# A change to a kernel

A Trainium2 kernel in raw Bass. Each change is traced through the code before it is run; then its result is given, and at the end why.

## The inputs

From the reference program:

~~~python
D_MODEL = 1024
BATCH = 1
SEQ = 512
DEPTH = 2
N_MIXERS = 2
PLE_DIM = 256
ATT_HEADS = 16
ATT_HEAD_DIM = 64
ATT_WIDTH = ATT_HEADS * ATT_HEAD_DIM
QUERY_BLOCK = 128
REC_HEADS = 8
REC_KEY_DIM = 128
REC_VAL_DIM = 128
REC_WIDTH = REC_HEADS * REC_KEY_DIM
REC_VWIDTH = REC_HEADS * REC_VAL_DIM
CHUNK = 64
N_ATT_LAYERS = (DEPTH + 1) // 2
N_REC_LAYERS = DEPTH // 2
EPS = 1e-6
DEPTH_2 = 1
HEAD_DIM = 64
N_HEADS_A = 8
N_HEADS_B = 8
WIDTH_A = N_HEADS_A * HEAD_DIM
WIDTH_B = N_HEADS_B * HEAD_DIM
ROPE_DIM = HEAD_DIM // 4
ROPE_THETA = 500000.0
IDX_HEADS = 8
IDX_DIM = 64
TOPK_MAX = 256
BLOCK_Q = 128
D_FF = 4 * D_MODEL
IN_SPLITS = (WIDTH_A, WIDTH_A, WIDTH_A,
             WIDTH_B, WIDTH_B, WIDTH_B,
             IDX_HEADS * IDX_DIM, IDX_DIM,
             IDX_HEADS,
             D_MODEL, D_MODEL)
IN_COLS = sum(IN_SPLITS)
_drawn_inputs = setup_inputs
def setup_inputs(seed=0):
    out = dict(first_inputs(seed))
    for name, value in second_inputs(seed + 1).items():
        if name != "x":
            out[name + "_2"] = value
    return out
def setup_inputs(seed=0):
    import zlib
    import numpy as np
    out = dict(_drawn_inputs(seed))
    spreads = {}
    factors = {'b_ada_2': 4.807, 'g_post_mix_2': 3.677, 'g_pre_ffn_2': 3.712, 'g_post_ffn_2': 3.82}
    for name, (base, spread) in spreads.items():
        noise = np.random.default_rng([zlib.crc32(name.encode()), seed]).standard_normal(out[name].shape)
        drawn = base * np.exp(spread * noise) if base else spread * noise
        out[name] = __import__('jax').numpy.asarray(drawn.astype(out[name].dtype))
    for name, factor in factors.items():
        out[name] = (out[name] * factor).astype(out[name].dtype)
    return out
~~~

## The kernel

This version passes the check below. Parts that the changes do not touch are left out, as marked.

~~~python
from contextlib import ExitStack
import numpy as np
import concourse.bass as bass
from concourse import mybir
P = 128
T = 512
TT = T // P
D = 1024
KT = D // P
G = 512
HD = 64
NEG = -3.0e38
# ... lines 13 to 15 left out
STK_UNIT = [(0, 0), (1, 0), (2, 0), (2, 256)]
STK_COLS = [512, 384, 384]
GATE_A = [3, 7, 0, 4, 1, 5, 2, 6]
# ... lines 19 to 25 stand in the diff
ALU = mybir.AluOpType
# ... lines 27 to 40 stand in the diff
for _name, *_use in STAGES:
# ... lines 42 to 47 stand in the diff
    def mark(self, ins):
        self.n += 1
# ... lines 50 to 52 left out
    def after(self, ins):
        self.mark(ins)
        self.wait()
def build(nc, a):
    ctx = ExitStack()
    with ctx:
        def sb(name, shape, dt=F32):
            return ctx.enter_context(nc.sbuf_tensor(name, shape, dt))
# ... lines 61 to 64 left out
        d_at = nc.sbuf_base
        slot["D"] = sb("slot_D", [P, 4096])
        feat = {x: slot[x][:, :].rearrange("p (k t) -> p k t", k=KT) for x in "ABCD"}
        tok = {x: slot[x][:, :].rearrange("p (t d) -> p t d", t=TT) for x in "ABCD"}
        xh, xl = sb("xh", [P, KT, T], F32R), sb("xl", [P, KT, T], F32R)
        y_at = nc.sbuf_base
        yh = sb("yh", [P, KT, T], F32R)
        yl_at = nc.sbuf_base
        yl = sb("yl", [P, KT, T], F32R)
        wk = nc.alloc_sbuf_tensor_at("work_hi", [P, KT, T], F32, offset=y_at)
        wl = nc.alloc_sbuf_tensor_at("work_lo", [P, KT, T], F32, offset=yl_at)
# ... lines 76 to 81 left out
        ev = sb("ev", [P, 4, T])
        grow = sb("gain_row", [P, D])
        mask = sb("causal_mask", [P, T])
        ident = sb("ident", [P, P])
# ... lines 86 to 88 left out
        lbc = sb("lb_cols", [P, 6, KT])
        stat = sb("stat", [P, 64])
# ... lines 91 to 96 stand in the diff
        rope = [slot["D"][:, 2048:2560], slot["D"][:, 2560:3072]]
        rope_t = slot["D"][:, 3200:3264].rearrange("p (a t f) -> p a t f", a=2, t=TT)
# ... lines 99 to 105 stand in the diff
        stk_sp = [[feat["A"][:, 3 * e + u, :] for u in range(3)] for e in range(2)]
        stk_at = [[feat["A"][:, 6, :], feat["A"][:, 7, :], slot["C"][:, 0:G]],
                  [slot["C"][:, j * D:j * D + G] for j in (1, 2, 3)]]
        isc = slot["A"][:, 2048:3328]
# ... lines 110 to 112 left out
            return wk[:, 6 + tile, :] if tile < 2 else feat["A"][:, tile - 2, :]
        r_f2 = wk[:, 0:4, :].rearrange("p a (b c) -> p (a b) c", b=2)
        r_tree = wl[:, 0:4, :].rearrange("p a (b c) -> p (a b) c", b=2)
# ... lines 116 to 128 stand in the diff
        bank_full, bank_free = sem("bank_full"), sem("bank_free")
        ev_free, hi_done = sem("ev_free"), sem("hi_done")
# ... lines 131 to 133 left out
        S = {}
        def sg(name):
            if name not in S:
                S[name] = sem(name)
            return S[name]
# ... lines 139 to 235 left out
        def _(pe):
# ... lines 237 to 267 left out
            def groups(name, count, kinds, skip=0, **kw):
                n0, c0 = BASE[name][0] + 4 * skip, BASE[name][1] + 2 * skip
                for g in range(count):
                    group(n0 + 4 * g, c0 + 2 * g, kinds, **kw)
            def transposes(name, src, ready, tiles=KT, skip=0):
                n0 = BASE[name][0]
                pe.wait_ge(*ready)
                for k in range(tiles):
                    n = n0 + k
                    pe.wait_ge(bank_free, n + 1)
                    for t in range(TT):
                        tr = pe.transpose(bank(n)[:, t * P:t * P + P], src[:, t, k * P:k * P + P], ident[:, :])
                    tr.then_inc(bank_full, 1)
            def split_of(name):
                return ev_free, BASE[name][2] + 4
            def beside(x, tile, k):
                c = BASE[x][1] + tile // 2
                cut = slice(tile % 2 * P, tile % 2 * P + P)
                if k == 0:
                    pe.wait_ge(sg(x + "_free"), tile + 1)
                    pe.wait_ge(w_ready, c + 3)
                w_h, w_l = beside_h[c % 2][:, k, cut], beside_l[c % 2][:, k, cut]
                pe.matmul(ps[:, 7, :], w_h, xh[:, k, :], start=k == 0, stop=False)
                pe.matmul(ps[:, 7, :], w_h, xl[:, k, :], start=False, stop=False)
                mm = pe.matmul(ps[:, 7, :], w_l, xh[:, k, :], start=False, stop=k == 7)
                if k == 7:
                    mm.then_inc(sg(x + "_full"), 1)
                    if tile % 2:
# ... lines 296 to 347 stand in the diff
                    mm = pe.matmul(ps[:, 7, 4 * n + c:4 * n + c + 1], ada_acc[n][:, c * P:c * P + P],
                                   one[:, :], start=True, stop=True)
            mm.then_inc(sg("ada_sum"), 1)
            pe.wait_ge(sg("fl_split"), 1)
            for t in range(TT):
                for k in range(KT):
# ... lines 354 to 356 left out
                    mm = pe.matmul(ps[:, 0, 16 * t:16 * t + 16], xl[:, k, cut], wsm_h[:, k, 0:16], start=False, stop=k == KT - 1)
            mm.then_inc(sg("fl_full"), 1)
            pe.wait_ge(sg("fl_rows"), 1)
# ... lines 360 to 370 stand in the diff
                pe.wait_ge(ev_free, BASE[f"pt{l}"][2] + 6)
                for n in range(2):
# ... lines 373 to 380 left out
            pe.sem_inc(sg("rec_full"), 2)
            pe.wait_ge(sg("f_ready"), KT)
# ... lines 383 to 441 left out
            for t in range(TT):
                for k in range(KT):
# ... lines 444 to 447 left out
                    mm = pe.matmul(o, xl[:, k, cut], wsm_h[:, k, :], start=False, stop=k == KT - 1)
            mm.then_inc(sg("ki_full"), 1)
            pe.wait_ge(sg("ki_rows"), 1)
            for t in range(TT):
                mm = pe.transpose(ps[:, 1, t * P:t * P + P], ev[:, 1, t * P:t * P + P], ident[:, :])
            mm.then_inc(sg("ki_turned"), 1)
            pe.wait_ge(sg("ki_ready"), 1)
            for q in range(TT):
                kw = (q + 1) * P
                for hh in range(8):
                    b = 8 * q + hh
                    hs = slice(HD * (hh % 2), HD * (hh % 2) + HD)
# ... lines 460 to 462 left out
                              start=True, stop=True).then_inc(sg("idx_full"), 1)
            pe.wait_ge(sg("idx_relu"), 32)
# ... lines 465 to 475 stand in the diff
            pe.wait_ge(sg("tri_in"), 16)
            for i in range(4):
# ... lines 478 to 499 stand in the diff
                                           stk_sp[e][u][:, o:o + (TT - j2) * P], start=False, stop=j2 == TT - 1)
                        if j < 3:
                            mm.then_inc(sg("stk_r"), 1)
                for unit in range(11, 16):
# ... lines 504 to 518 stand in the diff
            for g in range(4):
                group(n0 + 4 * g, c0 + g, True, act_h=yh, act_l=yl, a0=4 * (g % 2), chunks=1)
            groups("out2", 2, False, ready=(sg("merged"), 0))
            def rows_of(name, col):
                n0 = BASE[name][0]
                for b in range(2):
                    pe.wait_ge(bank_free, n0 + b + 1)
                    for k in range(4):
                        c = modc[:, col + 4 * b + k:col + 4 * b + k + 1]
                        mm = pe.matmul(bank(n0 + b)[:, k * P:k * P + P], c.broadcast_to([P, P]), ident[:, :],
                                       start=True, stop=True)
                    mm.then_inc(bank_full, 1)
# ... lines 531 to 545 left out
        def _(act):
# ... lines 547 to 557 left out
            def high_after(name, d=0):
                high(BASE[name][1] + d + 2)
# ... lines 560 to 572 left out
            def turned_with_gain(name, gains, bias=None, tiles=KT):
                n0, _, u0, _ = BASE[name]
                for k in range(tiles):
                    if gains is None:
                        empty_to_ev(n0 + k, u0 + k)
                    else:
                        empty_to_ev(n0 + k, u0 + k, ACT.Identity, scale=gains[:, k:k + 1],
                                    bias=0.0 if bias is None else bias[:, k:k + 1])
# ... lines 581 to 583 left out
            def empty_groups(name, count, dst, skip=0, **kw):
                for g in range(count):
                    high_after(name, skip // 2 + 2 * g)
                    empty_all(name, 4, lambda m: dst(4 * g + m), skip=skip + 4 * g, **kw)
                    high_after(name, skip // 2 + 2 * g + 1)
            def gated(name, gate, **gain):
                n0, _, u0, _ = BASE[name]
                for m in range(8):
                    act.activation(gate(m), gate(m), ACT.Silu).then_inc(sg(name + "_silu"), 1)
                    empty_to_ev(n0 + m, u0 + m, **gain)
            def token_dst(x, g=0):
                return lambda m: tok[x][:, m % 4, (m // 4 + g) * G:(m // 4 + g) * G + G]
            def emptied_with_squares(l, n0):
                for t in range(TT):
                    empty(n0 + t, token_dst("B", 1)(t))
                    square(f"post{l}", t, tok["B"], tok["D"], bank_free, n0 + t + 9)
            def out_and_ple(l):
                act.dma_start(tok_p, a["p"][l, 0].rearrange("(t p) d -> p t d", p=P)).then_inc(sg(f"p_in{l}"), 16)
                act.dma_start(grow[:, :], a["norm_post"][l].partition_broadcast(P)).then_inc(sg(f"grow{l}"), 16)
                empty_groups(f"outa{l}", 1, token_dst("B"))
                turned_with_gain(f"pt{l}", None, tiles=2)
                high_after(f"outb{l}")
# ... lines 606 to 621 left out
                square(f"norm{l + 1}", 3, h, tok["B"], sg(f"pg{l}_h"), 8)
                root(f"norm{l + 1}")
# ... lines 624 to 651 stand in the diff
            high(1)
            act.wait_ge(const_in, 16 * CONSTS)
            act.activation(stat[:, 40:48], stat[:, 32:40], ACT.Silu).then_inc(sg("c_silu"), 1)
            root("norm0")
            turned_with_gain("norm0", gcol[:, 0, :])
# ... lines 657 to 663 stand in the diff
            A.n += 1
# ... lines 665 to 672 stand in the diff
            turned_with_gain("norm1", gcol[:, 1, :])
            empty_groups("qfi1", 2, lambda m: feat["A"][:, m, :])
# ... lines 675 to 681 left out
            act.sem_inc(sg("g1_free"), 1)
            act.wait_ge(sg("f_ready"), KT)
            act.dma_start(ev[:, 0:2, :], a["c_levels"].rearrange("p (a s) -> p a s", a=2)).then_inc(sg("level_in"), 16)
            for i in range(4):
# ... lines 686 to 688 left out
                for e in range(2):
                    act.wait_ge(sg("kd_turned"), 2 * i + (e + 1))
                    act.activation(r_kt[e], ps[:, 3 + e, 0:384], ACT.Copy).then_inc(sg("kd_copied"), 1)
# ... lines 692 to 732 left out
            empty_groups("b2", 1, lambda m: feat["D"][:, m, :], scale=HD ** -0.5)
            empty_groups("b2", 1, lambda m: feat["D"][:, 4 + m, :], skip=4)
# ... lines 735 to 766 stand in the diff
            for g in range(4):
                for m in range(4):
# ... lines 769 to 777 left out
            empty_groups("out2", 1, token_dst("B"))
# ... lines 779 to 810 left out
        def _(dve):
# ... lines 812 to 822 left out
            def split_all(name, dst, tiles=KT, first=0):
                n0, _, u0, s0 = BASE[name]
                for k in range(tiles):
                    split(n0 + k, u0 + k, s0 + k, dst, first + k)
# ... lines 827 to 834 left out
                    dve.tensor_scalar(tok["D"][:, t, :], h[:, t, :], stat[:, 12 + t:13 + t], None, ALU.mult)\
                       .then_inc(sg(name + "_xn"), 1)
            def post(l, last=None):
# ... lines 838 to 841 left out
                    V.after(dve.tensor_tensor(grow[:, :], grow[:, :], slot["C"][:, 0:D], ALU.mult))
                for t in range(TT):
# ... lines 844 to 846 left out
                    dve.tensor_tensor(h[:, t, :], h[:, t, :], y, ALU.add).then_inc(last or sg(f"post{l}"), 1)
            def gated(name, gate):
                n0, _, u0, s0 = BASE[name]
                for m in range(8):
                    dve.wait_ge(sg(name + "_silu"), m + 1)
                    dve.wait_ge(bank_free, n0 + m + 9)
                    e = ev[:, (u0 + m) % 4, :]
                    V.after(dve.tensor_tensor(e, e, gate(m), ALU.mult))
                    split_tile(e, s0 + m, Y, m).then_inc(ev_free, 1)
            def out_and_ple(l):
# ... lines 857 to 861 left out
                for m in range(8):
                    n, t = divmod(m, 4)
                    dve.wait_ge(bank_free, n0 + m + 9)
                    e = ev[:, (u0 + m) % 4, :]
                    hh = h[:, t, n * G:n * G + G]
                    V.after(dve.tensor_tensor(e, e, tok["A"][:, t, n * G:n * G + G], ALU.mult))
# ... lines 868 to 901 stand in the diff
                for n in range(12):
                    acc = ada_acc[n]
                    for c in (2 * n, 2 * n + 1):
# ... lines 905 to 912 left out
                        dve.sem_inc(sg("ada_used"), 1)
                    dve.sem_inc(sg("ada_acc"), 1)
                dve.wait_ge(sg("ada_sum"), 1)
                V.after(dve.tensor_tensor(modc[:, :], modc[:, :], ps[:, 7, 0:48], ALU.add))
                for g, c in ((2, 8), (3, 32)):
                    dve.scalar_tensor_tensor(out=gcol[:, g, :], in0=modc[:, c:c + 8], scalar=1.0, in1=gcol[:, g, :],
                                             op0=ALU.add, op1=ALU.mult).then_inc(sg("gains2"), 1)
# ... lines 920 to 922 left out
            dve.tensor_tensor(lbc[:, 4, :], lbc[:, 1, :], lbc[:, 2, :], ALU.subtract).then_inc(sg("lb_sub"), 1)
# ... lines 924 to 929 left out
            dve.sem_inc(sg("fl_split"), 1)
# ... lines 931 to 936 left out
            dve.sem_inc(sg("fl_rows"), 1)
            dve.wait_ge(sg("fl_turned"), 1)
            C5, C6, C7 = (feat["D"][:, k, :] for k in (5, 6, 7))
# ... lines 940 to 943 left out
            dve.sem_inc(sg("fl_x"), 1)
            dve.wait_ge(sg("fl_ln"), 1)
            V.after(dve.tensor_scalar(C7, C7, 0.0, None, ALU.min))
            V.after(dve.tensor_tensor(C7, C7, C5, ALU.subtract))
# ... lines 948 to 960 stand in the diff
            V.after(dve.reciprocal(lbc[:, 1, :], lbc[:, 0, :]))
# ... lines 962 to 971 left out
            for m in range(8):
                dve.wait_ge(bank_free, n0 + 8 + m + 9)
                e = ev[:, (u0 + m) % 4, :]
                V.mark(dve.tensor_scalar(feat["B"][:, m, :], e, lbc[:, 0, m:m + 1], lbc[:, 1, m:m + 1], ALU.mult, ALU.add))
                V.after(dve.tensor_scalar(feat["C"][:, m, :], e, lbc[:, 5, m:m + 1], lbc[:, 0, m:m + 1], ALU.mult, ALU.add))
                dve.sem_inc(ev_free, 1)
# ... lines 978 to 993 left out
                        V.after(dve.tensor_tensor(q_[e], q_[e], feat["B"][:, 2 * i + e, :], ALU.mult))
# ... lines 995 to 1084 left out
            for q in range(TT):
                kw = (q + 1) * P
                strip = isc[:, KOFF[q]:KOFF[q] + kw]
                for hh in range(8):
# ... lines 1089 to 1094 left out
                    dve.sem_inc(sg("idx_acc"), 1)
# ... lines 1096 to 1098 left out
            for q in range(1, TT):
                kw = (q + 1) * P
                strip, w, e = isc[:, KOFF[q]:KOFF[q] + kw], tw[:, 0:kw], eq[:, 0:kw]
# ... lines 1102 to 1109 left out
                V.after(dve.tensor_scalar(stat[:, 25:26], stat[:, 24:25], -1.0, float(TOPK), ALU.mult, ALU.add))
                V.after(dve.tensor_tensor_scan(strip, e, e, 0.0, ALU.add, ALU.bypass))
# ... lines 1112 to 1120 stand in the diff
                return x.rearrange("p (a c) -> p a c", a=2)[:, :, 0:P] if u == 2 else x[:, 0:P].unsqueeze(1)
            def each(mask_, u):
                return mask_.unsqueeze(1).broadcast_to([P, 2 if u == 2 else 1, P])
# ... lines 1124 to 1148 stand in the diff
            n0, _, u0, s0 = BASE["merge2"]
            for g in range(4):
                for m in range(4):
                    k = 4 * (g // 2) + m
                    dve.wait_ge(bank_free, n0 + 4 * g + m + 9)
                    dve.wait_ge(sg("gates"), KT + (k + 1 if g % 2 else 4 * (g // 2)))
# ... lines 1155 to 1158 left out
                        V.after(dve.tensor_tensor(e, e, feat["D"][:, GATE_B[k], :], ALU.mult))
# ... lines 1160 to 1162 left out
                    dve.sem_inc(ev_free, 1)
# ... lines 1164 to 1193 left out
    sel = np.zeros((P, 16), np.float32)
# ... lines 1195 to 1234 left out
~~~

## The check

Each version is built for the chip and then run in the instruction-level simulator with its race detector on. The run must end, and the outputs must be finite and agree with the reference within bounds. A version can fail by a data race, a semaphore race, a deadlock, NaN or inf, wrong values, a read of memory that it has not written, or a refusal by the build. The simulator fills memory that was never written with NaN and refuses most reads of bytes that still belong to an earlier tile.

## Change 1, to the kernel above

~~~diff
--- before.py
+++ after.py
@@ -19,7 +19,6 @@
 GATE_B = [3, 7, 0, 4, 1, 5, 2, 6]
 TREE = {4: 0, 8: 128, 16: 192, 32: 224, 64: 240, 128: 248}
 KOFF = [0, 128, 384, 768]
-SPREAD = {2: [(), (0,), (1,), (2,), (3,), (4,), (5,), (6, 7)], 4: [(), (0, 1, 2), (3, 4), (5, 6, 7)]}
 F32 = mybir.dt.float32
 F32R = mybir.dt.float32r
 I32 = mybir.dt.int32
@@ -27,14 +26,14 @@
 ACT = mybir.ActivationFunctionType
 AX = mybir.AxisListType
 STAGES = [
-    ("norm0", 8, 0, 8, 8), ("qkv0", 24, 12, 0, 0), ("g0", 0, 4, 0, 0), ("at0", 8, 0, 8, 8),
+    ("norm0", 8, 0, 8, 8), ("qkv0", 24, 12, 0, 0), ("g0", 0, 4, 0, 0),
     ("outa0", 4, 2, 0, 0), ("pt0", 2, 0, 2, 2), ("outb0", 4, 2, 0, 0), ("pj0", 8, 2, 0, 0), ("ht0", 8, 0, 8, 8),
     ("pg0", 8, 4, 8, 0),
     ("norm1", 8, 0, 8, 8), ("qfi1", 24, 12, 8, 0), ("g1", 0, 4, 0, 0), ("at1", 8, 0, 8, 8),
     ("outa1", 4, 2, 0, 0), ("pt1", 2, 0, 2, 2), ("outb1", 4, 2, 0, 0), ("pj1", 8, 2, 0, 0), ("ht1", 8, 0, 8, 8),
     ("pg1", 8, 4, 8, 0),
     ("norm2", 8, 0, 8, 8), ("qi2", 8, 2, 4, 0), ("qka2", 16, 4, 8, 0), ("va2", 4, 2, 0, 0),
-    ("b2", 12, 6, 0, 0), ("ga2", 0, 4, 0, 0), ("at2", 4, 0, 4, 4), ("gb2", 0, 4, 0, 0), ("merge2", 16, 4, 16, 8), ("out2", 8, 4, 0, 0), ("ga2_0", 2, 0, 0, 0),
+    ("b2", 12, 6, 0, 0), ("ga2", 0, 4, 0, 0), ("gb2", 0, 4, 0, 0), ("merge2", 16, 4, 16, 8), ("out2", 8, 4, 0, 0), ("ga2_0", 2, 0, 0, 0),
     ("norm3", 8, 0, 8, 8), ("ffn", 96, 32, 96, 32), ("ga2_1", 2, 0, 0, 0),
 ]
 BASE, _at = {}, [0, 0, 0, 0]
@@ -42,6 +41,8 @@
     BASE[_name] = tuple(_at)
     _at = [a + b for a, b in zip(_at, _use)]
 CHUNKS = _at[1]
+def stk(i, e, u):
+    return 6 * i + 2 * (2 - u) + e + 1
 class Chain:
     def __init__(self, eng, sem):
         self.eng, self.sem, self.n = eng, sem, 0
@@ -91,6 +92,7 @@
         stat2 = sb("stat2", [P, 32])
         bfc = sb("b_f_col", [P, 1])
         sel = sb("head_select", [P, 16])
+        sel_neg = sb("head_select_neg", [P, 16], F32R)
         m8 = sb("max8", [P, 8])
         one = sb("one", [P, 1])
         perm = slot["D"][:, 3072:3200]
@@ -99,7 +101,7 @@
         wsm = slot["D"][:, 0:576].rearrange("p (k n) -> p k n", k=KT)
         wsm_h = nc.alloc_sbuf_tensor_at("w_small_hi", [P, KT, 72], F32R, offset=d_at + 4 * 576)
         wsm_l = nc.alloc_sbuf_tensor_at("w_small_lo", [P, KT, 72], F32R, offset=d_at + 4 * 1152)
-        ada_w = [feat["C"][:, 0:4, :], feat["C"][:, 4:8, :], wl[:, 0:4, :]]
+        ada_w = [wk[:, 0:4, :], wk[:, 4:8, :], wl[:, 0:4, :]]
         ada_acc = [wl[:, j, :] for j in range(4, 8)] + [ev[:, j, :] for j in range(4)] + [feat["D"][:, j, :] for j in range(4, 8)]
         tok_p = slot["C"][:, 0:1024].rearrange("p (t d) -> p t d", t=TT)
         tri, ones, strict, strict_neg = (grow[:, j * P:j * P + P] for j in range(4))
@@ -116,13 +118,12 @@
         r_kt = [wl[:, 4 + e, 0:384] for e in range(2)]
         r_st = [[wl[:, 4 + e, 384:512]] + [wl[:, 6, (2 * e + j) * P:(2 * e + j + 1) * P] for j in range(2)] for e in range(2)]
         r_junk = wl[:, 7, 0:2 * P]
-        bias_q = [nc.alloc_sbuf_tensor_at(f"bias_q{j}", [P, T], F32R, offset=d_at + 2048 * j) for j in range(4)]
         bias_k = nc.alloc_sbuf_tensor_at("bias_k", [P, T], F32R, offset=d_at + 2048 * 4)
-        tok_w = wk[:, :, :].rearrange("p (t a) c -> p t (a c)", t=TT)
-        top_o = wk[:, 4:8, :]
-        a_s, a_p = [wl[:, j, :] for j in (0, 1, 2)], [wl[:, j, :] for j in (3, 4, 5)]
+        fox_s = [[ev[:, e, :], ev[:, 2 + e, :], feat["D"][:, 5 + e, :]] for e in range(2)]
+        fox_p = [[feat["D"][:, 2 * j + e, :] for j in range(2)] for e in range(2)]
+        top_s = [[ev[:, e, :], ev[:, 2 + e, :], wl[:, 4 + e, :]] for e in range(2)]
+        top_p = [[wk[:, 4 + 2 * j + e, :] for j in range(2)] for e in range(2)]
         nmax, esum, rsum = stat[:, 16:24], stat[:, 48:56], stat[:, 56:64]
-        SB, TB, OB = (0, 1, 5), (2, 3), (4, 6)
         ps = ctx.enter_context(nc.psum_tensor("banks", [P, 8, 512], F32))
         w_landed = [sem(f"w_landed{s}") for s in range(2)]
         w_split, w_ready, w_free = sem("w_split"), sem("w_ready"), sem("w_free")
@@ -296,52 +297,55 @@
                         pe.drain().then_inc(w_free, 1)
             def all_banks_free(name):
                 pe.wait_ge(bank_free, BASE[name][0] + 8)
-            def attention(x, pairs, bias, side, tiles, q_of, k_of, v_of):
-                blocks = 8 * pairs
-                for t in range(blocks + 3):
-                    if t < blocks:
-                        hd, q = divmod(t, 4)
-                        hs, kw = slice(HD * (hd % 2), HD * (hd % 2) + HD), (q + 1) * P
-                        if t >= 3:
-                            pe.wait_ge(sg(x + "_max"), t - 2)
-                        mm = pe.matmul(ps[:, SB[t % 3], 0:kw], q_of(hd // 2)[hs, q * P:q * P + P], k_of(hd // 2)[hs, 0:kw],
-                                       start=True, stop=not bias)
+            def attention(x, pairs, bias, side, probs, turned, q_of, k_of, v_of):
+                steps, per = 4 * pairs, pairs // 2
+                units = KT // per
+                for t in range(steps + 3):
+                    if t < steps:
+                        i, q = divmod(t, 4)
+                        kw = (q + 1) * P
+                        banks = [ps[:, 2 * e + t % 2, 0:kw] for e in range(2)]
+                        if t >= 2:
+                            pe.wait_ge(sg(x + "_max"), 2 * (t - 1))
+                        for e in range(2):
+                            hs = slice(HD * e, HD * e + HD)
+                            mm = pe.matmul(banks[e], q_of(i)[hs, q * P:q * P + P], k_of(i)[hs, 0:kw], start=True, stop=not bias)
+                            if not bias:
+                                mm.then_inc(sg(x + "_scores"), 1)
                         if bias:
-                            if q == 0:
-                                pe.wait_ge(sg(x + "_bias"), hd + 1)
-                            mm = pe.matmul(ps[:, SB[t % 3], 0:kw], bias_q[hd % 4][:, q * P:q * P + P],
-                                           bias_k[:, 0:kw], start=False, stop=True)
-                        mm.then_inc(sg(x + "_scores"), 1)
-                    if t < blocks:
-                        steps = 16 // tiles
-                        for k in SPREAD[tiles][t % steps]:
-                            beside(side, t // steps, k)
-                    if 2 <= t < blocks + 2:
+                            for e in range(2):
+                                hs = slice(HD * e, HD * e + HD)
+                                pe.matmul(banks[e], sel_neg[hs, 2 * i + e:2 * i + e + 1].broadcast_to([HD, P]), bias_k[hs, 0:kw],
+                                          start=False, stop=True).then_inc(sg(x + "_scores"), 1)
+                        for k in range(units * (t % per), units * (t % per) + units):
+                            beside(side, t // per, k)
+                    if 2 <= t < steps + 2:
                         b = t - 2
-                        pe.wait_ge(sg(x + "_exp"), b + 1)
-                        if b >= 2:
-                            pe.wait_ge(sg(x + "_evac"), b - 1)
-                        for j in range(b % 4 + 1):
-                            mm = pe.transpose(ps[:, TB[b % 2], j * P:j * P + P], a_s[b % 3][:, j * P:j * P + P],
-                                              ident[:, :])
-                        mm.then_inc(sg(x + "_turned"), 1)
+                        for e in range(2):
+                            pe.wait_ge(sg(x + "_norm"), 2 * b + (e + 1))
+                            if b >= 1:
+                                pe.wait_ge(sg(x + "_evac"), 2 * b + e - 1)
+                            for j in range(b % 4 + 1):
+                                mm = pe.transpose(ps[:, 4 + e, j * P:j * P + P], probs[e][b % 3][:, j * P:j * P + P], ident[:, :])
+                            mm.then_inc(sg(x + "_turned"), 1)
                     if t >= 3:
                         b = t - 3
-                        hd, q = divmod(b, 4)
-                        pe.wait_ge(sg(x + "_evac"), b + 1)
-                        if b >= 2:
-                            pe.wait_ge(sg(x + "_out"), b - 1)
+                        i, q = divmod(b, 4)
+                        if q == 0 and i >= 1:
+                            pe.wait_ge(sg(x + "_out"), i)
+                        pe.wait_ge(sg(x + "_evac"), 2 * b + 2)
                         for j in range(q + 1):
-                            mm = pe.matmul(ps[:, OB[b % 2], 0:HD], a_p[b % 3][:, j * P:j * P + P],
-                                           v_of(j, hd), start=j == 0, stop=j == q)
+                            for e in range(2):
+                                mm = pe.matmul(ps[HD * e:HD * e + HD, 6, q * P:q * P + P], v_of(j, 2 * i + e),
+                                               turned[e][b % 2][:, j * P:j * P + P], start=j == 0, stop=j == q)
                         mm.then_inc(sg(x + "_summed"), 1)
-                pe.wait_ge(sg(x + "_out"), blocks)
-                pe.wait_ge(sg(side + "_free"), tiles * pairs // 2 + 1)
+                pe.wait_ge(sg(x + "_out"), pairs)
+                pe.wait_ge(sg(side + "_free"), KT + 1)
             pe.wait_ge(const_in, 16 * CONSTS)
             transposes("norm0", tok["D"], (sg("norm0_xn"), TT))
             groups("qkv0", 4, True, ready=split_of("norm0"))
             groups("qkv0", 2, False, skip=4)
-            all_banks_free("at0")
+            all_banks_free("outa0")
             pe.wait_ge(sg("ada_acc"), 12)
             for n in range(12):
                 for c in range(4):
@@ -360,11 +364,11 @@
             for t in range(TT):
                 mm = pe.transpose(ps[:, 1, t * P:t * P + P], ev[:, 0, t * P:t * P + P], ident[:, :])
             mm.then_inc(sg("fl_turned"), 1)
-            attention("fox", 8, True, "g0", 2, lambda p: feat["A"][:, p, :], lambda p: feat["B"][:, p, :],
-                      lambda j, hd: tok_w[:, j, HD * hd:HD * hd + HD])
-            transposes("at0", tok["C"], (sg("fox_out"), 64))
+            pe.wait_ge(sg("fox_bias"), 1)
+            attention("fox", 8, True, "g0", fox_s, fox_p, lambda i: feat["A"][:, i, :], lambda i: feat["B"][:, i, :],
+                      lambda j, hd: tok["C"][:, j, HD * hd:HD * hd + HD])
             def out_and_ple(l):
-                groups(f"outa{l}", 1, False, act_h=yh, act_l=yl, ready=split_of(f"at{l}"))
+                groups(f"outa{l}", 1, False, act_h=yh, act_l=yl, ready=split_of("at1") if l else (sg("fox_split"), 0))
                 transposes(f"pt{l}", tok_p, (sg(f"p_in{l}"), 16), tiles=2)
                 groups(f"outb{l}", 1, False, act_h=yh, act_l=yl)
                 n0, c0, _, _ = BASE[f"pj{l}"]
@@ -465,11 +469,9 @@
             n0, c0, _, _ = BASE["b2"]
             for g in range(3):
                 group(n0 + 4 * g, c0 + 2 * g, g < 2)
-            all_banks_free("at2")
-            attention("top", 4, False, "ga2", 4, lambda p: feat["B"][:, p, :], lambda p: feat["B"][:, 4 + p, :],
+            all_banks_free("merge2")
+            attention("top", 4, False, "ga2", top_s, top_p, lambda i: feat["B"][:, i, :], lambda i: feat["B"][:, 4 + i, :],
                       lambda j, hd: tok["C"][:, j, HD * hd:HD * hd + HD])
-            transposes("at2", top_o, (sg("top_out"), 32), tiles=4)
-            all_banks_free("merge2")
             def unit_bank(e, j, t0):
                 u, o = STK_UNIT[j]
                 return ps[:, 3 * e + u, o + (t0 - j) * P:o + (TT - j) * P]
@@ -478,22 +480,22 @@
                 qs, ks = feat["D"][:, i, :], feat["D"][:, 4 + i, :]
                 for unit in range(4):
                     beside("gb2", 2 * i, unit)
-                for e in range(2):
-                    hs = slice(HD * e, HD * e + HD)
-                    if i > 0:
-                        pe.wait_ge(sg("stk_att"), 6 * i - 3 * (1 - e))
-                    for j in reversed(range(TT)):
-                        mm = pe.matmul(unit_bank(e, j, j), ks[hs, j * P:j * P + P], qs[hs, j * P:T],
-                                       start=True, stop=True)
+                for j in reversed(range(TT)):
+                    for e in range(2):
+                        hs, u = slice(HD * e, HD * e + HD), STK_UNIT[j][0]
+                        if i > 0:
+                            pe.wait_ge(sg("stk_att"), stk(i - 1, e, u))
+                        mm = pe.matmul(unit_bank(e, j, j), ks[hs, j * P:j * P + P], qs[hs, j * P:T], start=True, stop=True)
                         if j < 3:
                             mm.then_inc(sg("stk_z"), 1)
                 for unit in range(4, 11):
                     beside("gb2", 2 * i + unit // 8, unit % 8)
-                for e in range(2):
-                    hs = slice(HD * e, HD * e + HD)
-                    for j in reversed(range(TT)):
-                        pe.wait_ge(sg("stk_sp"), 6 * i + (3 * e + 3 - STK_UNIT[j][0]))
+                for j in reversed(range(TT)):
+                    for e in range(2):
+                        hs = slice(HD * e, HD * e + HD)
+                        pe.wait_ge(sg("stk_sp"), stk(i, e, STK_UNIT[j][0]))
                         pe.matmul(unit_bank(e, j, j), ks[hs, j * P:j * P + P], qs[hs, j * P:T], start=True, stop=False)
+                    for e in range(2):
                         for j2 in range(j, TT):
                             u, o = STK_UNIT[j2]
                             mm = pe.matmul(unit_bank(e, j, j2), tri if j2 == j else ones,
@@ -504,15 +506,14 @@
                     beside("gb2", 2 * i + 1, unit % 8)
                 if i > 0:
                     pe.wait_ge(sg("stk_out"), i)
-                for e in range(2):
-                    hs = slice(HD * e, HD * e + HD)
-                    v0 = G + i * P + HD * e
-                    pe.wait_ge(sg("stk_att"), 6 * i + (3 * e + 3))
-                    for j in range(TT):
+                for j in range(TT):
+                    for e in range(2):
+                        hs, v0 = slice(HD * e, HD * e + HD), G + i * P + HD * e
                         u, o = STK_UNIT[j]
+                        pe.wait_ge(sg("stk_att"), stk(i, e, u))
                         mm = pe.matmul(ps[hs, 6, j * P:T], tok["C"][:, j, v0:v0 + HD], stk_at[e][u][:, o:o + (TT - j) * P],
                                        start=j == 0, stop=j == TT - 1)
-                    mm.then_inc(sg("stk_o"), 1)
+                mm.then_inc(sg("stk_o"), 1)
             pe.wait_ge(sg("stk_out"), 4)
             pe.wait_ge(sg("gb2_free"), 9)
             n0, c0, _, _ = BASE["merge2"]
@@ -624,28 +625,33 @@
             def beside(x, tile, dst):
                 act.wait_ge(sg(x + "_full"), tile + 1)
                 act.activation(dst, ps[:, 7, :], ACT.Copy).then_inc(sg(x + "_free"), 1)
-            def attention(x, pairs, side, tiles, dst):
-                blocks, steps = 8 * pairs, 16 // tiles
-                for t in range(blocks + 2):
-                    if t % steps == 0 and 0 < t <= blocks:
-                        beside(side, t // steps - 1, dst(t // steps - 1))
-                    if t % steps == 1 and t // steps % 2 == 0 and t > 1:
-                        high_after(side, t // steps // 2 - 1)
-                    if t < blocks:
-                        b = t
-                        kw = (b % 4 + 1) * P
-                        act.wait_ge(sg(x + "_max"), b + 1)
-                        act.activation(a_s[b % 3][:, 0:kw], a_s[b % 3][:, 0:kw], ACT.Exp, scale=-1.0,
-                                       bias=nmax[:, b % 8:b % 8 + 1], accum_out=esum[:, b % 8:b % 8 + 1])\
-                           .then_inc(sg(x + "_exp"), 1)
+            def attention(x, pairs, side, probs, turned, emptied):
+                steps, per = 4 * pairs, pairs // 2
+                for t in range(steps + 2):
+                    if t % per == 0 and 0 < t <= steps:
+                        emptied(t // per - 1)
+                    if t % per == 1 and t // per % 2 == 0 and t > 1:
+                        high_after(side, t // per // 2 - 1)
+                    if t < steps:
+                        for e in range(2):
+                            x_, c = probs[e][t % 3][:, 0:(t % 4 + 1) * P], 2 * (t % 4) + e
+                            act.wait_ge(sg(x + "_max"), 2 * t + (e + 1))
+                            act.activation(x_, x_, ACT.Exp, scale=-1.0, bias=nmax[:, c:c + 1], accum_out=esum[:, c:c + 1])\
+                               .then_inc(sg(x + "_exp"), 1)
                     if t >= 2:
                         b = t - 2
                         kw = (b % 4 + 1) * P
-                        act.wait_ge(sg(x + "_turned"), b + 1)
-                        if b >= 3:
-                            act.wait_ge(sg(x + "_summed"), b - 2)
-                        act.activation(a_p[b % 3][:, 0:kw], ps[:, TB[b % 2], 0:kw], ACT.Copy)\
-                           .then_inc(sg(x + "_evac"), 1)
+                        for e in range(2):
+                            act.wait_ge(sg(x + "_turned"), 2 * b + (e + 1))
+                            if b >= 2:
+                                act.wait_ge(sg(x + "_summed"), b - 1)
+                            act.activation(turned[e][b % 2][:, 0:kw], ps[:, 4 + e, 0:kw], ACT.Copy).then_inc(sg(x + "_evac"), 1)
+            def gate_of_fox(tile):
+                g, th = feat["A"][:, tile, :], feat["B"][:, tile, :]
+                act.wait_ge(sg("g0_full"), tile + 1)
+                act.activation(g, ps[:, 7, :], ACT.Copy, scale=0.5).then_inc(sg("g0_free"), 1)
+                act.wait_ge(sg("g0_free"), tile + 2)
+                act.activation(th, g, ACT.Tanh).then_inc(sg("g0_tanh"), 1)
             for t in range(TT):
                 square("norm0", t, h, tok["B"], sg("x_in"), 16)
             high(0)
@@ -657,7 +663,7 @@
             act.dma_start(wsm[:, :, 0:16], cols(win0, 4 * D, 16, kn=KT)).then_inc(sg("fl_in"), 16)
             empty_groups("qkv0", 2, lambda m: feat["A"][:, m, :], scale=HD ** -0.5)
             empty_groups("qkv0", 2, lambda m: feat["B"][:, m, :], skip=8)
-            empty_groups("qkv0", 2, lambda m: tok_w[:, m % 4, (m // 4) * G:(m // 4) * G + G], skip=16)
+            empty_groups("qkv0", 2, lambda m: tok["C"][:, m % 4, (m // 4) * G:(m // 4) * G + G], skip=16)
             act.wait_ge(sg("fl_x"), 1)
             A.after(act.activation(feat["D"][:, 5, :], feat["D"][:, 7, :], ACT.Abs))
             act.activation(feat["D"][:, 5, :], feat["D"][:, 5, :], ACT.Exp, scale=-1.0).then_inc(act_self, 1)
@@ -665,8 +671,7 @@
             A.wait()
             act.activation(feat["D"][:, 5, :], feat["D"][:, 5, :], ACT.Ln, bias=1.0).then_inc(sg("fl_ln"), 1)
             act.sem_inc(sg("g0_free"), 1)
-            attention("fox", 8, "g0", 2, lambda tile: feat["A"][:, tile, :])
-            gated("at0", lambda m: feat["A"][:, m, :])
+            attention("fox", 8, "g0", fox_s, fox_p, gate_of_fox)
             act.wait_ge(sg("lb_sub"), 1)
             act.activation(lbc[:, 3:5, :], lbc[:, 3:5, :], ACT.Exp).then_inc(sg("lb_exp"), 1)
             out_and_ple(0)
@@ -735,32 +740,30 @@
             empty_groups("b2", 1, lambda m: tok["C"][:, m, G:D], skip=8)
             act.dma_start(grow[:, 0:512], a["c_stick"]).then_inc(sg("tri_in"), 16)
             act.sem_inc(sg("ga2_free"), 1)
-            attention("top", 4, "ga2", 4, lambda tile: feat["A"][:, tile, :] if tile < 2 else feat["B"][:, GATE_A[tile], :])
-            turned_with_gain("at2", None, tiles=4)
+            attention("top", 4, "ga2", top_s, top_p, lambda tile: beside(
+                "ga2", tile, feat["A"][:, tile, :] if tile < 2 else feat["B"][:, GATE_A[tile], :]))
             for k in range(KT):
                 src = feat["A"][:, GATE_A.index(k), :] if GATE_A.index(k) < 2 else feat["B"][:, k, :]
                 act.activation(feat["B"][:, k, :], src, ACT.Sigmoid).then_inc(sg("gates"), 1)
             act.wait_ge(sg("gates"), KT)
             for i in range(4):
-                for e in range(2):
-                    for u in (2, 1, 0):
-                        act.wait_ge(sg("stk_z"), 6 * i + (3 * e + 3 - u))
-                        w = STK_COLS[u]
-                        act.activation(stk_sp[e][u][:, 0:w], ps[:, 3 * e + u, 0:w], ACT.Abs).then_inc(sg("stk_abs"), 1)
-                    for u in (2, 1, 0):
-                        act.wait_ge(sg("stk_abs"), 6 * i + (3 * e + 3 - u))
-                        x = stk_sp[e][u][:, 0:STK_COLS[u]]
-                        act.activation(x, x, ACT.Exp, scale=-1.0).then_inc(sg("stk_exp"), 1)
-                for e in range(2):
-                    for u in (2, 1, 0):
-                        act.wait_ge(sg("stk_exp"), 6 * i + (3 * e + 3 - u))
-                        x = stk_sp[e][u][:, 0:STK_COLS[u]]
-                        act.activation(x, x, ACT.Ln, bias=1.0).then_inc(sg("stk_ln"), 1)
-                for e in range(2):
-                    for u in (2, 1, 0):
-                        act.wait_ge(sg("stk_arg"), 6 * i + (3 * e + 3 - u))
-                        w = STK_COLS[u]
-                        act.activation(stk_at[e][u][:, 0:w], ps[:, 3 * e + u, 0:w], ACT.Exp).then_inc(sg("stk_att"), 1)
+                units = [(e, u) for u in (2, 1, 0) for e in range(2)]
+                for e, u in units:
+                    act.wait_ge(sg("stk_z"), stk(i, e, u))
+                    w = STK_COLS[u]
+                    act.activation(stk_sp[e][u][:, 0:w], ps[:, 3 * e + u, 0:w], ACT.Abs).then_inc(sg("stk_abs"), 1)
+                for e, u in units:
+                    act.wait_ge(sg("stk_abs"), stk(i, e, u))
+                    x = stk_sp[e][u][:, 0:STK_COLS[u]]
+                    act.activation(x, x, ACT.Exp, scale=-1.0).then_inc(sg("stk_exp"), 1)
+                for e, u in units:
+                    act.wait_ge(sg("stk_exp"), stk(i, e, u))
+                    x = stk_sp[e][u][:, 0:STK_COLS[u]]
+                    act.activation(x, x, ACT.Ln, bias=1.0).then_inc(sg("stk_ln"), 1)
+                for e, u in units:
+                    act.wait_ge(sg("stk_arg"), stk(i, e, u))
+                    w = STK_COLS[u]
+                    act.activation(stk_at[e][u][:, 0:w], ps[:, 3 * e + u, 0:w], ACT.Exp).then_inc(sg("stk_att"), 1)
                 high_after("gb2", i)
             act.wait_ge(sg("gb2_moved"), 2)
             n0, _, u0, _ = BASE["merge2"]
@@ -868,34 +871,41 @@
                     V.after(dve.tensor_tensor(hh, hh, e, ALU.add))
                     dve.sem_inc(ev_free, 1)
                     dve.sem_inc(sg(f"pg{l}_h"), 1)
-            def attention(x, pairs, strip, out, bias, side, tiles):
-                def head_bias(hd):
-                    dve.tensor_scalar(bias_q[hd % 4][:, :], feat["D"][:, 7, :], sel[:, hd:hd + 1], None, ALU.mult)\
-                       .then_inc(sg(x + "_bias"), 1)
-                blocks, steps = 8 * pairs, 16 // tiles
-                if bias:
-                    head_bias(0)
-                    head_bias(1)
-                for t in range(blocks + 4):
-                    if bias and t % 4 == 1 and t // 4 + 2 < 2 * pairs:
-                        head_bias(t // 4 + 2)
-                    if t < blocks:
-                        b = t
-                        kw = (b % 4 + 1) * P
-                        dve.wait_ge(sg(x + "_scores"), b + 1)
-                        if b >= 3:
-                            dve.wait_ge(sg(x + "_turned"), b - 2)
-                        dve.tensor_tensor_reduce(a_s[b % 3][:, 0:kw], ps[:, SB[b % 3], 0:kw], strip(b % 4), -1.0,
-                                                 -NEG, ALU.add, ALU.min, nmax[:, b % 8:b % 8 + 1])\
-                           .then_inc(sg(x + "_max"), 1)
-                    if t >= 4:
-                        b = t - 4
-                        q, o = b % 4, b % 8
-                        dve.wait_ge(sg(x + "_exp"), b + 1)
-                        V.after(dve.reciprocal(rsum[:, o:o + 1], esum[:, o:o + 1]))
-                        dve.wait_ge(sg(x + "_summed"), b + 1)
-                        dve.tensor_scalar(out[:, q, b // 4 * HD:b // 4 * HD + HD], ps[:, OB[b % 2], 0:HD],
-                                          rsum[:, o:o + 1], None, ALU.mult).then_inc(sg(x + "_out"), 1)
+            def attention(x, pairs, strip, probs, output):
+                steps = 4 * pairs
+                for t in range(steps + 4):
+                    if t >= 7 and t % 4 == 3:
+                        output(t // 4 - 1)
+                    if t < steps:
+                        for e in range(2):
+                            c = 2 * (t % 4) + e
+                            kw = (t % 4 + 1) * P
+                            dve.wait_ge(sg(x + "_scores"), 2 * t + (e + 1))
+                            if t >= 3:
+                                dve.wait_ge(sg(x + "_turned"), 2 * t + (e - 5))
+                            dve.tensor_tensor_reduce(probs[e][t % 3][:, 0:kw], ps[:, 2 * e + t % 2, 0:kw], strip(t % 4), -1.0,
+                                                     -NEG, ALU.add, ALU.min, nmax[:, c:c + 1]).then_inc(sg(x + "_max"), 1)
+                    if 1 <= t <= steps:
+                        b = t - 1
+                        c = 2 * (b % 4)
+                        dve.wait_ge(sg(x + "_exp"), 2 * b + 2)
+                        V.after(dve.reciprocal(rsum[:, c:c + 2], esum[:, c:c + 2]))
+                        for e in range(2):
+                            x_ = probs[e][b % 3][:, 0:(b % 4 + 1) * P]
+                            dve.tensor_scalar(x_, x_, rsum[:, c + e:c + e + 1], None, ALU.mult).then_inc(sg(x + "_norm"), 1)
+            def gated_output_of_fox(i):
+                g, w = feat["A"][:, i, :], feat["B"][:, i, :]
+                dve.wait_ge(sg("g0_tanh"), i + 1)
+                V.after(dve.scalar_tensor_tensor(out=g, in0=w, scalar=1.0, in1=g, op0=ALU.add, op1=ALU.mult))
+                dve.wait_ge(sg("fox_summed"), 4 * i + 4)
+                V.after(dve.tensor_tensor(w, ps[:, 6, :], g, ALU.mult))
+                dve.sem_inc(sg("fox_out"), 1)
+                V.after(dve.tensor_copy(yh[:, i, :], w))
+                dve.tensor_tensor(yl[:, i, :], w, yh[:, i, :].bitcast(F32), ALU.subtract).then_inc(sg("fox_split"), 1)
+            def output_of_top(i):
+                dve.wait_ge(sg("top_summed"), 4 * i + 4)
+                V.after(dve.tensor_copy(yh[:, i, :], ps[:, 6, :]))
+                dve.tensor_tensor(yl[:, i, :], ps[:, 6, :], yh[:, i, :].bitcast(F32), ALU.subtract).then_inc(sg("top_out"), 1)
             def modulation():
                 dve.memset(one[:, :], 1.0)
                 dve.wait_ge(sg("c_silu"), 1)
@@ -948,13 +958,11 @@
             V.after(dve.tensor_tensor_scan(C6, C7, C7, 0.0, ALU.add, ALU.bypass))
             V.after(dve.tensor_copy(bias_k[:, :], C6))
             V.after(dve.tensor_tensor(C5, C6, bias_k[:, :].bitcast(F32), ALU.subtract))
-            V.after(dve.tensor_copy(C7[0:32, :], bias_k[0:32, :].bitcast(F32)))
-            V.after(dve.tensor_copy(C7[32:64, :], C5[32:64, :]))
-            V.after(dve.memset(C7[64:128, :], -1.0))
+            V.after(dve.tensor_copy(bias_k[32:64, :], C5[32:64, :]))
             V.after(dve.tensor_copy(bias_k[96:128, :], C5[96:128, :]))
-            V.after(dve.tensor_scalar(bias_k[0:64, :], C5[0:64, :], 0.0, 1.0, ALU.mult, ALU.add))
-            attention("fox", 8, lambda q: mask[:, 384 - q * P:512], tok["C"], True, "g0", 2)
-            gated("at0", lambda m: feat["A"][:, m, :])
+            V.after(dve.tensor_scalar(sel_neg[:, :], sel[:, :], -1.0, None, ALU.mult))
+            dve.sem_inc(sg("fox_bias"), 1)
+            attention("fox", 8, lambda q: mask[:, 384 - q * P:512], fox_s, gated_output_of_fox)
             out_and_ple(0)
             dve.wait_ge(sg("lb_exp"), 1)
             V.after(dve.tensor_tensor(lbc[:, 0, :], lbc[:, 3, :], lbc[:, 4, :], ALU.add))
@@ -1112,9 +1120,8 @@
                 V.after(dve.scalar_tensor_tensor(out=e, in0=strip, scalar=stat[:, 25:26], in1=e, op0=ALU.is_le, op1=ALU.mult))
                 V.after(dve.tensor_tensor(w, w, e, ALU.add))
                 V.after(dve.tensor_scalar(strip, w, 1.0, -NEG, ALU.subtract, ALU.mult))
-            dve.wait_ge(bank_free, BASE["at2"][0] + 8)
-            attention("top", 4, lambda q: isc[:, KOFF[q]:KOFF[q] + (q + 1) * P], top_o, False, "ga2", 4)
-            split_all("at2", Y, tiles=4)
+            dve.wait_ge(bank_free, BASE["merge2"][0] + 8)
+            attention("top", 4, lambda q: isc[:, KOFF[q]:KOFF[q] + (q + 1) * P], top_s, output_of_top)
             dve.wait_ge(sg("tri_in"), 16)
             dve.sem_inc(sg("gb2_free"), 1)
             def diagonals(x, u):
@@ -1124,25 +1131,24 @@
             for i in range(4):
                 dve.wait_ge(sg("gb2_full"), 2 * i + 1)
                 dve.tensor_copy(ev[:, 0, :] if i == 0 else feat["D"][:, i - 1, :], ps[:, 7, :]).then_inc(sg("gb2_free"), 1)
-                for e in range(2):
-                    for u in (2, 1, 0):
-                        dve.wait_ge(sg("stk_ln"), 6 * i + (3 * e + 3 - u))
-                        x, w = stk_sp[e][u], STK_COLS[u]
-                        V.after(dve.scalar_tensor_tensor(out=x[:, 0:w], in0=ps[:, 3 * e + u, 0:w], scalar=0.0,
-                                                         in1=x[:, 0:w], op0=ALU.max, op1=ALU.add))
-                        V.after(dve.tensor_tensor(diagonals(x, u), diagonals(x, u), each(strict, u), ALU.mult))
-                        dve.sem_inc(sg("stk_sp"), 1)
-                for e in range(2):
-                    for u in (2, 1, 0):
-                        dve.wait_ge(sg("stk_r"), 6 * i + (3 * e + 3 - u))
-                        x = diagonals(ps[:, 3 * e + u, :], u)
-                        dve.tensor_tensor(x, x, each(strict_neg, u), ALU.add).then_inc(sg("stk_arg"), 1)
+                units = [(e, u) for u in (2, 1, 0) for e in range(2)]
+                for e, u in units:
+                    dve.wait_ge(sg("stk_ln"), stk(i, e, u))
+                    x, w = stk_sp[e][u], STK_COLS[u]
+                    V.after(dve.scalar_tensor_tensor(out=x[:, 0:w], in0=ps[:, 3 * e + u, 0:w], scalar=0.0,
+                                                     in1=x[:, 0:w], op0=ALU.max, op1=ALU.add))
+                    V.after(dve.tensor_tensor(diagonals(x, u), diagonals(x, u), each(strict, u), ALU.mult))
+                    dve.sem_inc(sg("stk_sp"), 1)
+                for e, u in units:
+                    dve.wait_ge(sg("stk_r"), stk(i, e, u))
+                    x = diagonals(ps[:, 3 * e + u, :], u)
+                    dve.tensor_tensor(x, x, each(strict_neg, u), ALU.add).then_inc(sg("stk_arg"), 1)
                 if i == 3:
                     for j in range(2):
                         dve.tensor_copy(feat["D"][:, 3 + 4 * j, :], ev[:, j, :]).then_inc(sg("gb2_moved"), 1)
                 dve.wait_ge(sg("gb2_full"), 2 * i + 2)
                 dve.tensor_copy(ev[:, 1, :] if i == 0 else feat["D"][:, i + 3, :], ps[:, 7, :]).then_inc(sg("gb2_free"), 1)
-                dve.wait_ge(sg("stk_o"), 2 * i + 2)
+                dve.wait_ge(sg("stk_o"), i + 1)
                 V.after(dve.tensor_copy(yh[:, i + 4, :], ps[:, 6, :]))
                 dve.tensor_tensor(yl[:, i + 4, :], ps[:, 6, :], yh[:, i + 4, :].bitcast(F32), ALU.subtract)\
                    .then_inc(sg("stk_out"), 1)
~~~

### Trace

1. Hunks in order.
   - `SPREAD` goes; `at0` and `at2` leave `STAGES`; `stk(i, e, u)` is added.
   - `sel_neg` is added. `ada_w` moves from slot C to `wk`. `bias_q`, `tok_w`, `top_o`, `a_s`, `a_p` go. `fox_s`, `fox_p`, `top_s`, `top_p` appear in `ev`, slot D, `wl` and `wk`.
   - PE attention works on head pairs: scores in banks 0-3, transposes in 4-5, output in 6, side matmuls in 7. The `at0`/`at2` transposes go, and outa0 waits on `fox_split`.
   - The PE stick section is reordered and `stk_o` counts once per pair.
   - ACT gets a new attention and `gate_of_fox`. V moves to `tok["C"]`, and `gated("at0")` and the `at2` emptying go.
   - DVE gets new attention, `_norm`, output functions writing yh/yl, a new bias build, and the stick order.

2. Bases. `at0` took 8 banks, 8 ev and 8 splits; `at2` took 4, 4, 4. Chunk counts are zero for both, so weight parity stays. ev moves by 8 and by 4, both whole turns of four. The bank number moves by 4 after the `at2` site, but `all_banks_free("merge2")` and the DVE wait on `BASE["merge2"][0] + 8` name the same point. Consistent.

3. Does moving `ada_w` to `wk` hurt? yh is first written in `gated_output_of_fox`, after `ada_sum` and the fl stage on DVE. V now goes to `tok["C"]`, which `ada_w` has left. No overlap is seen.

4. Bias. Old terms were q_hi + q_lo − k_hi − k_lo. New `bias_k` holds hi in rows 0:32 and 64:96, and the remainder in 32:64 and 96:128. `sel_neg` rows `hs` give −k_hi − k_lo for each e. The q term is constant along a row, and softmax divides it out. `sel_neg` is written before `sg("fox_bias")`, and PE waits for 1. C5 is D[5], and its last read is under `V.after` before attention. Sound.

5. Score and probability slots, first trips. At t=2 PE waits `_max` ≥ 2, so bank 2e+0 of step 0 is read. DVE at t=3 waits `_turned` ≥ 1+e, so slot 0 has been transposed. PE transposes b=1 after `_evac` ≥ 1+e, so bank 4+e is empty. ACT evacuates b=2 after `_summed` ≥ 1, so `turned[e][0]` is read. At t=16 the numbers are 30, 27+e, b=14 with evac 27+e, and summed 13: the same relations. Columns c of `esum` return after four steps, and Exp at t+4 follows a `_max` that DVE issues after its awaited reciprocal. Closed.

6. Is bank 6 safe? Both halves use different quadrants, and each q group finishes before the next start in its quadrants. The Trainium skill's PSUM page keeps clearing to the bank times the quadrants written. DVE reads after `_summed` ≥ 4i+4, and PE begins pair i+1 only after `_out` ≥ i+1. This holds for fox and top.

7. Could output handling deadlock? DVE at t=7 needs `_summed` 4 and `g0_tanh` 1. PE t=6 supplies b=3 from max 10, norm 10 and evac 8, all made by DVE t≤5 and ACT t=5. ACT t=4 supplies the gate. The last, DVE t=35, needs summed 32, PE's t=34. No cycle.

8. Does `gate_of_fox` overwrite live Q or K? Tile i is full at PE t=4i+3, after that pair's last score matmuls. In-order matmul completion makes A[i] and B[i] dead. The tanh waits `g0_free` ≥ tile+2, counting the initial increment. Closed.

9. V in `tok["C"]` has a new later neighbour: `tok_p = slot["C"][:, 0:1024]`. That is token tile 0 of V, all 16 heads. ACT starts `out_and_ple(0)` with `act.dma_start(tok_p, ...)`. What holds it?
   - ACT's last attention trip is t=33, b=31: it waits `fox_turned` 63 and 64, with `fox_summed` ≥ 30, then increments `fox_evac` to 64.
   - PE's trip t=34, b=31 waits `fox_evac` ≥ 64 and then reads `v_of(0, 14)` and `v_of(0, 15)`, which are `tok["C"][:, 0, 896:1024]`, bytes inside `tok_p`.
   - ACT next runs `high_after("g0", 3)` within t=33, ahead of the evacuation. It then waits `lb_sub`, whose increment stands on DVE before fox attention, runs one small Exp, and issues the DMA.
   - Nothing after evac 64 waits for `fox_summed` 32, `fox_out` 8 or `fox_split`.

10. Was there a guard before? V lay in `tok_w` in `wk`, and `gated("at0")` made ACT empty the `at0` transposes, which PE ran after `fox_out` 64. That also protected slot C. Both the move and the removal take it away. A hidden line does not fit: the `def out_and_ple(l)` header and its first DMA are printed adjacently, as are attention, `lb_sub` and the call. b=30's matmuls come after b=31's transposes on PE and are only known to have reached summed 30, so they are exposed too. Even if the DMA's first-byte latency lets the matmuls finish in practice, no semaphore orders write after read.

11. Other late uses. `ev` slots of fox are rewritten for `pt0` after that stage's bank is full, behind the transposes on PE. `tok["B"]` for outa0 is written after PE saw `fox_split`. Both close.

12. Stick order. stk(0,0,2)=1, stk(0,1,2)=2, then 3, 4 for u=1 and 5, 6 for u=0; PE increments for j=2, 1, 0 with e inside, matching. For i=3 they run 19 to 24. PE's j=3 uses the u=2 waits. `stk_o` rises to i+1, as DVE now waits. Bank 6 is gated by `stk_out` ≥ i. Closed. Top's wk[4:8] and wl[4:6] do not meet yh/yl 0..3 written by `output_of_top`.

13. Weighing: the only fault found is the unordered pair, ACT's p DMA writing slot C 0:1024 against PE's last fox value matmuls reading columns 896:1024 of it. It lies on every schedule as a missing order and comes early in the program. The forecast is a data race report.

Verdict before the run: it fails with a data race (chance of passing: 8 in 100).

### Result

The version failed with a data race.

~~~text
RaceCondition: Single-core race (core 0)
WRITE(slot_C) without proper synchronization with prior op READ(slot_C) which is PE instruction #1383, but this WRITE is only synchronized with PE instructions through #1382. The current op is SDMA packets on HWDGE queue of Activation (qActDynamicHW) engines 0,1,2,3,4,5,6,7,8,9,10,11,12,13,14,15 (#1 on engine 0).
Prior Instruction I-2268 :  PE Matmult wait:S[fox_evac]>=62 out=[dt.float32@banks_set+3328:[[4096, 64], [1, 128]]] in=[dt.float32@slot_D_set:[[4096, 128], [1, 128]], dt.float32@slot_C_set+896:[[4096, 128], [1, 64]]] start_tensor_calc=True stop_tensor_calc=False tile_size=(128, 64) tile_position=(0, 0) 
Current Instruction I-9565 : ACT DMACopy out=[dt.float32@slot_C_set:[[4096, 128], [256, 4], [1, 256]]] in=[dt.float32@p_dram_set:[[256, 128], [32768, 4], [1, 256]]] queue=qActDynamicHW mode=Copy oob_is_err=True cce_op=AluOpType.bypass single_packet=False ant_dge_precooked=True  update:S[p_in0]+=16
~~~

## Trying a fix

Step 9 already found it. The write is `act.dma_start(tok_p, ...)`, with `update:S[p_in0]+=16`; the read is `v_of(0, 14)` at column 896 of slot C, with `fox_evac` at 62 counted. A repair must hold that DMA until `fox_summed` reaches 32; layer 1 keeps its path.

~~~diff
--- before.py
+++ after.py
@@ -675,4 +675,5 @@
             act.wait_ge(sg("lb_sub"), 1)
             act.activation(lbc[:, 3:5, :], lbc[:, 3:5, :], ACT.Exp).then_inc(sg("lb_exp"), 1)
+            act.wait_ge(sg("fox_summed"), 32)
             out_and_ple(0)
             turned_with_gain("norm1", gcol[:, 1, :])
~~~

PE increments `fox_summed` once for each of 32 blocks, the last after every read of V, so 32 closes the write after read. PE's last block needs from ACT only `fox_evac` 64, which stands before the new wait, so no cycle arises. The count is exact and no space is taken. What remains is a second fault behind the first, in the later `outa0`, top or stick sections, whose printed orders appear closed. Chance of passing: 80 in 100.

The patched version passed the check.

The run confirms that the wait on `fox_summed` 32 closes the reported pair and that no further fault shows in the check; the patched version was not run on a chip. The patch cures the fault. It also holds back the `grow` DMA, which writes no byte that the value matmuls read; both DMAs wait because the line stands before `out_and_ple(0)`. The word "must" in the try is too strict: a wait on `fox_out` 8 at the same place, or a `tok_p` placed outside the bytes of V, would also remove this conflict.

## Why change 1 failed

The deciding rule is in the Trainium skill's architecture page: engines run in parallel and only semaphores order them. Before the change V lay in `tok_w`, and ACT's `gated("at0", ...)` emptied transposes of `tok["C"]` that PE ran after `fox_out` 64. A chip has the same hazard, since a DMA landing early would replace V; whether the timing ever allows it is not run.

The trace in hindsight. Step 9 decided it by following `tok_p` against V's new place, and step 10 added the block that the message names, with the right reason. Both hold.

Step 4 rests on left-out lines: which rows `sel` fills is not printed, yet `sel_neg` is now read only in the 64 rows of each head. Steps 2 and 11 lean on the unprinted `bank` and `group`.

The patched version adds only one wait and passes, so the doubts closed in steps 2 to 8, 11 and 12 show no fault in the simulator.

To carry over. When a tensor moves into a buffer that a later write reuses, or a stage that made the writing or issuing engine wait is removed, check the last semaphore values that this engine has waited for against the final reader. A wait on the last transposes does not cover value matmuls issued after them.
